# GLA output projection rebuilt as Strassen-Winograd block products for the first four row blocks, with weight combinations prepared during the first layer's down projection

A Trainium2 kernel in Tile, reviewed for correctness before it was run.

## The reference

~~~python
import jax, jax.numpy as jnp
from jax import lax
import numpy as np
D_MODEL = 1024
BATCH = 1
SEQ = 1024
DEPTH = 2
N_MIXERS = 2
NORM_EPS = 1e-5
DILATED_GROUPS = ((128, 1), (512, 4), (2048, 16))
N_GROUPS = len(DILATED_GROUPS)
ATTN_HEADS = 8
HEAD_DIM = D_MODEL // ATTN_HEADS
ATTN_WIDTH = ATTN_HEADS * HEAD_DIM
ATTN_IN = N_GROUPS * 3 * ATTN_WIDTH
ATTN_BLOCK = 128
ROPE_THETA = 10000.0
GLA_HEADS = 4
GLA_KEY_DIM = D_MODEL // 2
GLA_VAL_DIM = D_MODEL
GLA_DK = GLA_KEY_DIM // GLA_HEADS
GLA_DV = GLA_VAL_DIM // GLA_HEADS
GLA_GATE_RANK = 16
GLA_GATE_NORMALIZER = 16.0
GLA_CHUNK = 64
GLA_IN = 2 * GLA_KEY_DIM + 2 * GLA_VAL_DIM + GLA_GATE_RANK
D_FF = 4 * D_MODEL
kernel_name = "hybrid_dilated_attn_gla_sqrelu"
def rmsnorm(x, w):
    xf = x.astype(jnp.float32)
    y = xf * lax.rsqrt(jnp.mean(xf * xf, axis=-1, keepdims=True) + NORM_EPS)
    return (y * w.astype(jnp.float32)).astype(x.dtype)
def rope_tables(seq_len, dim):
    pos = jnp.arange(seq_len, dtype=jnp.float32)
    inv_freq = ROPE_THETA ** (-jnp.arange(0, dim, 2, dtype=jnp.float32) / dim)
    ang = pos[:, None] * inv_freq[None, :]
    return jnp.cos(ang), jnp.sin(ang)
def apply_rope(t, cos, sin):
    tf = t.astype(jnp.float32)
    half = tf.shape[-1] // 2
    t1, t2 = tf[..., :half], tf[..., half:]
    c = cos[None, :, None, :]
    s = sin[None, :, None, :]
    return jnp.concatenate([t1 * c - t2 * s, t2 * c + t1 * s], axis=-1)
def dilated_group_attention(q, k, v, dil, n_back):
    B, S, H, D = q.shape
    L = S // dil
    def to_res(t):
        return t.reshape(B, L, dil, H, D).transpose(0, 2, 3, 1, 4)
    C = min(ATTN_BLOCK, L)
    nb = -(-L // C)
    Lp = nb * C
    K = n_back + C
    qr = jnp.pad(to_res(q), ((0, 0), (0, 0), (0, 0), (0, Lp - L), (0, 0)))
    qr = qr.reshape(B, dil, H, nb, C, D)
    kv_pad = ((0, 0), (0, 0), (0, 0), (n_back, Lp - L), (0, 0))
    kr = jnp.pad(to_res(k), kv_pad)
    vr = jnp.pad(to_res(v), kv_pad)
    idx = jnp.arange(nb)[:, None] * C + jnp.arange(K)[None, :]
    kb = kr[:, :, :, idx, :]
    vb = vr[:, :, :, idx, :]
    s = jnp.einsum('bzhnqd,bzhnkd->bzhnqk', qr, kb)
    qi = jnp.arange(C)[:, None]
    kj = jnp.arange(K)[None, :]
    rel = qi - kj + n_back
    key_idx = jnp.arange(nb)[:, None, None] * C + kj[None] - n_back
    mask = (rel >= 0) & (rel <= n_back) & (key_idx >= 0)
    s = jnp.where(mask, s, -jnp.inf)
    m = jnp.max(s, axis=-1, keepdims=True)
    p = jnp.exp(s - m)
    l = jnp.sum(p, axis=-1)
    o = jnp.einsum('bzhnqk,bzhnkd->bzhnqd', p, vb) / l[..., None]
    lse = m[..., 0] + jnp.log(l)
    o = o.reshape(B, dil, H, Lp, D)[:, :, :, :L]
    o = o.transpose(0, 3, 1, 2, 4).reshape(B, S, H, D)
    lse = lse.reshape(B, dil, H, Lp)[:, :, :, :L]
    lse = lse.transpose(0, 3, 1, 2).reshape(B, S, H)
    return o, lse
def dilated_attention(h, w_in, w_out):
    B, S, _ = h.shape
    qkv = (h @ w_in).reshape(B, S, N_GROUPS, 3, ATTN_HEADS, HEAD_DIM)
    cos, sin = rope_tables(S, HEAD_DIM)
    outs, lses = [], []
    for g, (window, dil) in enumerate(DILATED_GROUPS):
        q = apply_rope(qkv[:, :, g, 0], cos, sin) * (HEAD_DIM ** -0.5)
        k = apply_rope(qkv[:, :, g, 1], cos, sin)
        v = qkv[:, :, g, 2].astype(jnp.float32)
        o_g, lse_g = dilated_group_attention(q, k, v, dil, window // dil)
        outs.append(o_g)
        lses.append(lse_g)
    alpha = jax.nn.softmax(jnp.stack(lses, axis=0), axis=0)
    o = jnp.sum(alpha[..., None] * jnp.stack(outs, axis=0), axis=0)
    return o.reshape(B, S, ATTN_WIDTH).astype(h.dtype) @ w_out
def gla_mixer(h, w_in, w_gate_up, b_gate, norm_w, w_out):
    B, S, _ = h.shape
    nc = S // GLA_CHUNK
    proj = h @ w_in
    s1 = GLA_KEY_DIM
    s2 = 2 * GLA_KEY_DIM
    s3 = s2 + GLA_VAL_DIM
    s4 = s3 + GLA_VAL_DIM
    q, k, v = proj[..., :s1], proj[..., s1:s2], proj[..., s2:s3]
    g_out, gate_lr = proj[..., s3:s4], proj[..., s4:]
    gk = gate_lr @ w_gate_up + b_gate
    log_a = jax.nn.log_sigmoid(gk.astype(jnp.float32)) / GLA_GATE_NORMALIZER
    def chunked(t, d):
        t = t.astype(jnp.float32).reshape(B, nc, GLA_CHUNK, GLA_HEADS, d)
        return t.transpose(0, 3, 1, 2, 4)
    qc = chunked(q, GLA_DK) * (GLA_DK ** -0.5)
    kc = chunked(k, GLA_DK)
    vc = chunked(v, GLA_DV)
    b = jnp.cumsum(chunked(log_a, GLA_DK), axis=-2)
    b_last = b[..., -1:, :]
    q_t = qc * jnp.exp(b)
    k_t = kc * jnp.exp(-b)
    causal = jnp.tril(jnp.ones((GLA_CHUNK, GLA_CHUNK), dtype=bool))
    A = jnp.where(causal, jnp.einsum('bhncd,bhnsd->bhncs', q_t, k_t), 0.0)
    o_intra = jnp.einsum('bhncs,bhnsv->bhncv', A, vc)
    U = jnp.einsum('bhncd,bhncv->bhndv', kc * jnp.exp(b_last - b), vc)
    decay = jnp.exp(b_last[..., 0, :])
    def step(state, inp):
        u, a = inp
        return a[..., None] * state + u, state
    init = jnp.zeros((B, GLA_HEADS, GLA_DK, GLA_DV), jnp.float32)
    _, s_prev = lax.scan(step, init, (jnp.moveaxis(U, 2, 0), jnp.moveaxis(decay, 2, 0)))
    s_prev = jnp.moveaxis(s_prev, 0, 2)
    o = o_intra + jnp.einsum('bhncd,bhndv->bhncv', q_t, s_prev)
    o = o.transpose(0, 2, 3, 1, 4).reshape(B, S, GLA_HEADS, GLA_DV)
    o = rmsnorm(o, norm_w)
    gate = jax.nn.silu(g_out.astype(jnp.float32)).reshape(B, S, GLA_HEADS, GLA_DV)
    o = (o * gate).reshape(B, S, GLA_VAL_DIM).astype(h.dtype)
    return o @ w_out
def sq_relu_mlp(h, w_up, w_down):
    a = jax.nn.relu(h @ w_up)
    return (a * a) @ w_down
def setup_inputs(seed: int = 0) -> dict:
    key = jax.random.key(seed)
    ks = jax.random.split(key, 16)
    n_attn = (DEPTH + 1) // N_MIXERS
    n_gla = DEPTH // N_MIXERS
    def w(k, shape, fan_in):
        return jax.random.normal(k, shape, jnp.float32) * (fan_in ** -0.5)
    def gain(k, shape):
        return 1.0 + 0.02 * jax.random.normal(k, shape, jnp.float32)
    return {
        "x": jax.random.normal(ks[0], (BATCH, SEQ, D_MODEL), jnp.float32),
        "norm_mix_w": gain(ks[1], (DEPTH, D_MODEL)),
        "norm_mlp_w": gain(ks[2], (DEPTH, D_MODEL)),
        "final_norm_w": gain(ks[3], (D_MODEL,)),
        "attn_w_in": w(ks[4], (n_attn, D_MODEL, ATTN_IN), D_MODEL),
        "attn_w_out": w(ks[5], (n_attn, ATTN_WIDTH, D_MODEL), ATTN_WIDTH),
        "gla_w_in": w(ks[6], (n_gla, D_MODEL, GLA_IN), D_MODEL),
        "gla_w_gate_up": w(ks[7], (n_gla, GLA_GATE_RANK, GLA_KEY_DIM), GLA_GATE_RANK),
        "gla_b_gate": 0.02 * jax.random.normal(ks[8], (n_gla, GLA_KEY_DIM), jnp.float32),
        "gla_norm_w": gain(ks[9], (n_gla, GLA_DV)),
        "gla_w_out": w(ks[10], (n_gla, GLA_VAL_DIM, D_MODEL), GLA_VAL_DIM),
        "mlp_w_up": w(ks[11], (DEPTH, D_MODEL, D_FF), D_MODEL),
        "mlp_w_down": w(ks[12], (DEPTH, D_FF, D_MODEL), D_FF),
    }
def reference(x, norm_mix_w, norm_mlp_w, final_norm_w, attn_w_in, attn_w_out,
              gla_w_in, gla_w_gate_up, gla_b_gate, gla_norm_w, gla_w_out,
              mlp_w_up, mlp_w_down):
    for i in range(DEPTH):
        h = rmsnorm(x, norm_mix_w[i])
        j = i // N_MIXERS
        if i % N_MIXERS == 0:
            x = x + dilated_attention(h, attn_w_in[j], attn_w_out[j])
        else:
            x = x + gla_mixer(h, gla_w_in[j], gla_w_gate_up[j], gla_b_gate[j],
                              gla_norm_w[j], gla_w_out[j])
        h = rmsnorm(x, norm_mlp_w[i])
        x = x + sq_relu_mlp(h, mlp_w_up[i], mlp_w_down[i])
    return rmsnorm(x, final_norm_w)
_drawn_inputs = setup_inputs
def setup_inputs(seed=0):
    import zlib
    import numpy as np
    out = dict(_drawn_inputs(seed))
    spreads = {}
    factors = {'norm_mix_w': 2.924,
     'final_norm_w': 9.054,
     'gla_b_gate': 8.0,
     'gla_norm_w': 20.291,
     'norm_mlp_w': 2.728}
    for name, (base, spread) in spreads.items():
        noise = np.random.default_rng([zlib.crc32(name.encode()), seed]).standard_normal(out[name].shape)
        drawn = base * np.exp(spread * noise) if base else spread * noise
        out[name] = __import__('jax').numpy.asarray(drawn.astype(out[name].dtype))
    for name, factor in factors.items():
        out[name] = (out[name] * factor).astype(out[name].dtype)
    return out
~~~

## The kernel before

This version passed the check below.

Parts that the change does not touch are left out, as marked.

~~~python
import math
from collections import deque
from contextlib import ExitStack
import concourse.bass as bass
import concourse.tile as tile
from concourse import mybir
from concourse._compat import with_exitstack
F32 = mybir.dt.float32
F32R = mybir.dt.float32r
BF16 = mybir.dt.bfloat16
U32 = mybir.dt.uint32
U16 = mybir.dt.uint16
AF = mybir.ActivationFunctionType
OP = mybir.AluOpType
AX = mybir.AxisListType
PSUM = bass.MemoryType.PSUM
DRAM = bass.MemoryType.DRAM
P = 128
D = 1024
S = 1024
NB = S // P
KT = D // P
HEADS = 8
HD = 128
AW = HEADS * HD
NG = 3
FF = 4096
EPS = 1e-5
GH = 4
DK = 128
DV = 256
RANK = 16
CH = 64
GNORM = 16.0
NEG = -1e30
RAW = 4
@with_exitstack
def hybrid_trunk(ctx, tc, x, norm_mix, norm_mlp, norm_fin, a_in, a_out, g_in, g_up, g_b, g_nw,
# ... lines 39 to 41 left out
    cst = ctx.enter_context(tc.tile_pool(name="cst", bufs=1))
    wk = ctx.enter_context(tc.tile_pool(name="wk", bufs=1))
    psp = ctx.enter_context(tc.tile_pool(name="psp", bufs=8, space=PSUM))
    drp = ctx.enter_context(tc.tile_pool(name="drp", bufs=1, space=DRAM))
    ctx.enter_context(tc.manual_schedule())
    def h8(shape, dt, name):
        return wk.tile(shape, dt, name=name, tag="h8", bufs=12)
    def k4(shape, dt, name):
        return wk.tile(shape, dt, name=name, tag="k4", bufs=25)
    def t2(shape, dt, name):
        return wk.tile(shape, dt, name=name, tag="t2", bufs=8)
    def r6(shape, name):
        return wk.tile(shape, F32, name=name, tag="r6", bufs=1)
    def sm(shape, name):
        return wk.tile(shape, F32, name=name, tag="sm", bufs=19)
    def bank(name):
        return psp.tile([P, 512], F32, name=name, tag="ps", bufs=8)
# ... lines 59 to 64 left out
    def run_due():
        while True:
# ... lines 67 to 70 left out
            due[1]()
    def tick():
        now[0] += 1
        run_due()
# ... lines 75 to 89 left out
    class Weights:
        def __init__(self):
            self.slots = []
            self.by = []
# ... lines 94 to 100 left out
            self.raws = {}
        def add(self, src, by=None):
            self.slots.append(src)
            self.by.append(by)
# ... lines 105 to 134 left out
        def pump(self):
# ... lines 136 to 140 left out
            if n > 0:
                self.prep(self.second)
        def take(self, n):
            while self.nprep < self.used + n:
                self.prep(dve)
            got = [self.parts.pop(i) for i in range(self.used, self.used + n)]
            self.used += n
            return got
        def free(self, n):
            self.freed += n
    W = Weights()
    def cols(w, c0, n, k0=0, nk=KT):
        return w.rearrange("(kt p) c -> p kt c", p=P)[:, k0:k0 + nk, c0:c0 + n]
    def add_two(w, c0, c1):
        W.add(cols(w, c0, 128))
        W.add(cols(w, c1, 128))
    def add_rows(w, k0, by=None):
        for k in range(2):
            W.add(w[P * (k0 + k):P * (k0 + k + 1), :], by and by(k0 + k))
# ... lines 160 to 166 left out
    ident = cst.tile([P, P], F32, name="ident")
    masks = cst.tile([P, 384], F32, name="masks")
    def load_norm_w(row):
        t = k4([P, D], F32, "wbc")
        sp.dma_start(t, bass.AP(tensor=row.tensor, offset=row.offset, ap=[[0, P], [1, D]]))
        return t
    def mm3(ps, sh, sl, mh, ml, start, stop):
        pe.matmul(ps, sh, mh, start=start, stop=False)
        pe.matmul(ps, sh, ml, start=False, stop=False)
        pe.matmul(ps, sl, mh, start=False, stop=stop)
    def split(hi, lo, src, on_act=True):
        if on_act:
            act.activation(hi, src, AF.Copy)
        else:
            dve.tensor_copy(hi, src)
        dve.tensor_tensor(lo, src, hi.bitcast(F32), op=OP.subtract)
    def rstd_of(ss, n, scale):
        v = sm([P, n], "v")
        y = sm([P, n], "y")
# ... lines 186 to 194 left out
    def row_rstd(rows):
# ... lines 196 to 200 left out
        return rstd_of(ss, n, 1.0 / D)
    def norm_scale(rows, wbc, order=(0, 512), step=512, y=None):
        y = row_rstd(rows) if y is None else y
        xn = [k4([P, D], F32, "xn") for _ in rows]
# ... lines 205 to 209 left out
    def transpose_pair(src, hi, lo):
# ... lines 211 to 214 left out
        split(hi, lo, ps)
    def dense_T(w, hT, half, done, more=None, first=None):
        ps = bank("pd")
        for kt in range(KT):
# ... lines 219 to 230 left out
    class Split:
        def __init__(self, hi, lo):
            self.hi, self.lo = hi, lo
        @staticmethod
# ... lines 235 to 244 left out
    wscr = [drp.tile([4 * P * D], U16, name=f"wscr{p}") for p in range(2)]
    class Halves:
        def __init__(self, xs, wbc, up, spill):
            self.xs, self.wbc, self.up, self.spill = xs, wbc, up, spill
            self.xn, self.y = {}, {}
# ... lines 250 to 271 left out
        def flip(self, p):
            self.place(p)
            for k in range(2):
                o = self.a[p // 2, k][0].bitcast(U16)[:, :, 512 * (p % 2):512 * (p % 2) + 512]
                sp.dma_start(o, wscr[p][512 * 512 * k:512 * 512 * (k + 1)].rearrange("(r c) -> r c", c=512), transpose=True)
        def turn(self, p, pairs=(0, 2, 1, 3)):
            self.place(p)
            xn = self.xn[p]
            for kp in pairs:
# ... lines 281 to 286 left out
                act.activation(dst[:, 2 * (kp % 2):2 * (kp % 2) + 2, 256 * (p % 2):256 * (p % 2) + 256], ps, AF.Copy)
        def split(self, name, src, c, hi, lo):
            h = self.up.h
            if name not in h:
# ... lines 291 to 294 left out
            for x, t, r in pieces(c, src, s.hi, s.lo):
                dve.tensor_tensor(r, x, t.bitcast(F32), op=OP.subtract)
        def combine(self, c, to, x, y, op):
            for t, u, v in pieces(c, to, x, y):
                dve.tensor_tensor(t, u, v, op=op)
# ... lines 300 to 318 left out
        def sum2(self, c):
            self.combine(c, self.s2, self.s1, self.a[0, 0], OP.subtract)
        def middle(self, tb):
            if tb == 5:
                self.turn(1)
            elif tb == 6:
                self.split("a11", self.a[0, 0], 1, self.one, self.one)
                self.split("a12", self.a[0, 1], 1, self.one, self.one)
        def after(self, tb):
            up = self.up
            if tb == 7:
# ... lines 330 to 351 left out
            elif tb == 5:
                up.stage(0, 2)
        def finish(self):
            up, a = self.up, self.a
            P1, P2, P6, P5, P7, P4, P3 = range(7)
            def split(name, src, lo):
                for c in range(2):
                    self.split(name, src, c, self.one, lo)
# ... lines 360 to 432 left out
    NP = FF // 256
    ORDER = ("a12", "a11", "s1", "s2", "s4", "s3", "a22")
    KEEP = ("a11", "a12", "a22", "s1", "s2", "s3", "s4")
    class Up:
        OPERANDS = ("a11", "a12", "s2", "s1", "s3", "a22", "s4")
        flat = 3
        def __init__(self, i):
            self.w = m_up[i]
            self.count = NP
# ... lines 442 to 560 left out
        def squared(self, p, s):
# ... lines 562 to 567 left out
            else:
                self.square(st["c12"])
                self.store(p, 2, st["rb"][:, 1:2, :])
                self.store(p, 1, st["c12"][:, None, :])
        def store(self, p, i, t):
            sp.dma_start(acts[p // 2][i:i + t.shape[1], p % 2].rearrange("i p c -> p i c"), t)
        def sums(self, p):
            st = self.st.pop(p)
            c11, c12, rb = st["c11"], st["c12"], st["rb"]
# ... lines 577 to 584 left out
        def run(self, tail):
# ... lines 586 to 612 left out
            self.add(3, 5)
            self.sums(2)
            self.squared(3, 5)
            self.stage(4, 4)
# ... lines 617 to 619 left out
            for p in range(4, NP):
                for s in range(7):
# ... lines 622 to 628 left out
                    if p < 6 and s == 1:
                        self.squared(p - 1, 6)
                    if s == 1:
                        self.sums(p - 1)
                        self.load(p + 2)
                    if (p, s) == (4, 2):
                        self.add(4, 1)
                    elif s > 0 and not (p < 6 and s == 1):
                        self.done(p, s - 1)
                    if (p, s) == (4, 3):
                        self.squared(4, 1)
                    self.stage(p + 1, s)
                    if p == NP - 1:
                        tail(s)
            self.h.clear()
        def end(self):
            self.done(NP - 1, 6)
            self.sums(NP - 1)
    og = [drp.tile([S, NG, HD + 2], F32, name=f"og{h}") for h in range(HEADS)]
    oscr = drp.tile([S, D], F32, name="oscr")
    yscr = [[drp.tile([4 * P * DV], U16, name=f"yscr{h}_{p}") for p in range(NB // 2)] for h in range(GH - 1)]
    xscr = drp.tile([S, D], F32, name="xscr")
    xmid = drp.tile([S, D], F32, name="xmid")
    acts = [drp.tile([7, 2, P, 512], F32, name=f"acts{m}") for m in range(8)]
    vscr = drp.tile([S, NG, AW], F32, name="vscr")
    gvscr = drp.tile([S, D], F32, name="gvscr")
    ggscr = drp.tile([S, D], F32, name="ggscr")
    class Values:
        STEPS = 14 * NG
        small = False
        ahead = (1,)
        BLOCKS = ((1, 0), (0, 0), (0, 1), (1, 1), (1, 1), None, (1, 0))
        def __init__(self):
            self.h, self.raw, self.kept, self.cut, self.acc, self.c, self.t = {}, {}, {}, {}, {}, {}, {}
        @staticmethod
        def place(n):
            g, r = divmod(n, 14)
            return g, r // 2, r % 2
        def load(self, n):
            if n >= self.STEPS:
                return
            g, q, m = self.place(n)
            if q == 5:
                return
            k, c = self.BLOCKS[q]
            if q in (1, 2):
                t = self.kept[g, q, m] = k4([P, 2, 512], F32, "kept")
            else:
                t = self.raw[n] = k4([P, 2, 512], F32, "raw")
            w, c0 = self.source(g)
            sp.dma_start(t, cols(w, c0 + 512 * c, 512, 4 * k + 2 * m, 2))
        def source(self, g):
            return a_in, g * 3 * AW + 2 * AW
        def prep(self, n):
            if n < self.STEPS:
                self.rounded(n)
                self.remain(n)
        def total(self, n):
            g, q, m = self.place(n)
            sub = lambda o, a, b: dve.tensor_tensor(o, a, b, op=OP.subtract)
            if q in (0, 4):
                t = self.raw.pop(n)
            elif q == 1:
                t = self.kept[g, 1, m]
            elif q == 2:
                t = self.kept[g, 2, m]
                sub(t, t, self.kept[g, 1, m])
            elif q == 3:
                t = self.kept[g, 2, m]
                sub(t, self.raw.pop(n), t)
            elif q == 5:
                t = self.kept.pop((g, 1, m))
                sub(t, self.kept[g, 2, m], t)
            else:
                t = self.raw.pop(n)
# ... lines 704 to 745 left out
        def made(self, c, g, rows, cols):
            sp.dma_start(vscr[rows, g, cols], c)
        def sums(self, n):
            g, q, m = self.place(n)
            if q == 0 and g and m == 0:
# ... lines 751 to 772 left out
    class Mixed(Values):
        STEPS = 28
        small = True
        ahead = ()
        def __init__(self):
            super().__init__()
            self.quad, self.todo, self.open, self.last = {}, deque(), [], []
# ... lines 780 to 848 left out
    pscr = [drp.tile([2 * P * 512], U16, name=f"pscr{n}") for n in range(8)]
    nscr = [0]
    class Attention:
        def __init__(self, g, h, qT, kT):
            self.g, self.h, self.qT, self.kT, self.st = g, h, qT, kT, {}
            self.scr, self.by_dma = {}, False
# ... lines 855 to 862 left out
        def soft(self, j):
# ... lines 864 to 876 left out
            self.st[j] = tile_, self.row
        def turn(self, j):
            tile_, row = self.st[j]
            pt = tile_[:, 0, :].rearrange("p (i k) -> p i k", i=2)
# ... lines 881 to 921 left out
        def values(self, j):
# ... lines 923 to 934 left out
            if j % 2:
# ... lines 936 to 943 left out
                else:
                    sp.dma_start(to.rearrange("(p r) c -> p r c", r=8)[:, 2 * j - 2:2 * j + 2, :], row)
        def plan(self, c, points, turn, values, flip=None):
            self.by_dma = flip is not None and self.g in (0, 2) and self.h < HEADS - 1
            if flip is not None and not self.by_dma:
# ... lines 949 to 962 left out
    class Heads(Up):
        SLOTS = (0, 1, 3, 2, 6, 4, 5)
        flat = HEADS * NG
        def __init__(self, h):
            self.h = h
            self.raw, self.raw1, self.part, self.t, self.st = {}, {}, {}, {}, {}
# ... lines 969 to 979 left out
        def column(self, p, b, half, bank_, e):
# ... lines 981 to 985 left out
            sp.dma_start(w[64:128, :], c[0:64, :])
            def turn():
                sl = slice(512 * half, 512 * half + 512)
                if (p, b) not in self.dst:
# ... lines 990 to 1040 left out
        POINTS = (8, 8, 12, 12), (11, 12, 15, 16), (21, 21, 25, 25), (14, 14, 19, 19)
        SINGLE = (8, 10, 12, 14), (12, 14, 16, 18), (14, 16, 18, 20)
        def follow(self, p, c, points):
# ... lines 1044 to 1048 left out
            a.plan(c, *points)
    def merge_load(h, half, rows=None, groups=slice(0, NG)):
        if rows is None:
            rows = (h8([P, 4, NG, HD + 2], F32, "rows") if h == HEADS - 1 and half else
# ... lines 1053 to 1082 left out
    def merges(h, done):
# ... lines 1084 to 1086 left out
        def start(half):
            part[half] = merge_weights(rows[half])
        def finish(half):
            done(h, half, merge(rows.pop(half), *part.pop(half)))
        return load, start, finish
# ... lines 1092 to 1108 left out
    def merged(h, half, o):
        if h < HEADS - 1:
            sp.dma_start(oscr[512 * half:512 * half + 512, HD * h:HD * h + HD].rearrange("(b p) c -> p b c", p=P), o)
        else:
            def last():
                t_head(h, half, o)
                reached.add((0, half))
# ... lines 1116 to 1121 left out
    def halved(y, scr):
# ... lines 1123 to 1125 left out
        pool.dma_start(scr.rearrange("(b p c) -> p b c", b=2, p=P), part.rearrange("p (b c) -> p b c", b=2))
    def flip_gla(t, h, p):
        sp.dma_start(t.rearrange("p k t -> p (k t)").bitcast(U16).rearrange("p (k r) -> p k r", k=2),
                     yscr[h][p].rearrange("(r c) -> r c", c=DV), transpose=True)
    def ahead_k4(p):
        t = k4([P, 4, 256], F32, "ol")
        for h in range(2):
# ... lines 1133 to 1540 left out
    class Turned:
        def __init__(self, o, src_x, flipped=False):
            self.o, self.n, self.src_x, self.loaded, self.flipped = o, 0, src_x, set(), flipped
            self.xs = []
            self.t = ([h8([P, 2, S], F32R, "oTh") for _ in range(2)], [h8([P, 2, S], F32R, "oTl") for _ in range(2)])
        def load_x(self, tb):
            if tb < NB and tb not in self.loaded:
                self.loaded.add(tb)
                while len(self.xs) < 4:
                    self.xs.append(h8([P, 2, D], F32, "xs"))
                sp.dma_start(self.xs[tb // 2][:, tb % 2, :], self.src_x[128 * tb:128 * tb + 128, :])
        def turn(self, p):
            if self.n == p < 4:
                self.n += 1
# ... lines 1555 to 1563 left out
    for p in range(heads.count):
# ... lines 1565 to 1578 left out
        heads.run_head(p)
    def drain_to(mark):
        while mark not in reached:
            steps.popleft()()
# ... lines 1583 to 1603 left out
    tail()
    def out_proj(layer, wbc_row, o, up):
        oT, xs, load_x = o.t, o.xs, o.load_x
        load_x(0)
# ... lines 1608 to 1611 left out
        w = W.take(4)
        def add_block(tb, lhs, w, n, quiet=False, woven=False):
            last = tb == NB - 1 and n == 1
            ps = bank("pd")
            for k in range(4):
# ... lines 1617 to 1619 left out
                if last:
                    W.free(1)
                if woven and k % 2:
                    steps.popleft()()
            xx = xs[tb // 2][:, tb % 2, 512 * n:512 * n + 512]
            if woven:
                tick()
            dve.tensor_tensor(xx, ps, xx, op=OP.add)
            if quiet:
                W.pump()
            elif not woven:
                tick()
        for tb in range(NB):
            if not layer and tb == 1:
                o.turn(1)
            if tb % 2 == 0:
                if layer or tb:
                    o.turn(tb // 2 + 1)
                if layer and tb < 4:
                    o.o.append(ahead_k4(tb // 2 + 2))
            load_x(tb + 2)
            if tb == (NB - 4 if layer else 3):
                W.limit = 6
            if tb == NB - 1:
                W.limit = 8
            for n in range(2):
                add_block(tb, lambda k: tuple(t[k // 2][:, k % 2, 128 * tb:128 * tb + 128] for t in oT), w, n,
                          layer == 0 and tb == NB - 1 and n == 1, layer == 0 and tb + n == 0)
        drain_to((layer, 0))
        W.limit = 5
        w = W.take(4)
        wbc = load_norm_w(wbc_row)
        st = Halves(xs, wbc, up, xmid)
        for tb in range(NB):
            if tb == 2:
                drain_to((layer, 1))
            for n in range(2):
                if n:
                    st.middle(tb)
                add_block(tb, lambda k: tuple(t[:, k % 2, 128 * (tb % 4):128 * (tb % 4) + 128]
                                              for t in oT1[tb // 4, k // 2]), w, n)
            st.after(tb)
        oT1.clear()
        rate[0] = 1
        st.finish()
    class Down:
        def __init__(self, i, next_norm, spill):
            self.w = m_down[i].rearrange("(m j k p) c -> m k p j c", j=2, k=2, p=P)
            self.next_norm, self.spill = next_norm, spill
            self.sin, self.raw, self.cut = {}, {}, {}
            self.br, self.tc, self.xs = [], [], [None] * 4
            self.acc = {}
            self.fin = {}
        def fetch(self, n):
            if n < 56:
                q, m = divmod(n, 8)
                t = self.sin[n] = k4([P, 2, 512], F32, "sin")
                sp.dma_start(t, acts[m][KEEP.index(ORDER[q])].rearrange("j p c -> p j c"))
        def load(self, n):
            if n >= 56:
                return
            q, m = divmod(n, 8)
            if q == 5:
                return
            k, c = ((1, 0), (0, 0), (0, 1), (1, 1), (1, 1), None, (1, 0))[q]
            if q in (1, 2):
                kept = self.br if q == 1 else self.tc
                if m % 2 == 0:
                    kept.append(h8([P, 4, 512], F32, "kept"))
                t = kept[m // 2][:, 2 * (m % 2):2 * (m % 2) + 2, :]
            else:
                t = self.raw[n] = k4([P, 2, 512], F32, "raw")
            sp.dma_start(t, self.w[m, k][:, :, 512 * c:512 * c + 512])
        def prep(self, n):
            if n >= 56:
                return
            q, m = divmod(n, 8)
            kept = lambda x: x[m // 2][:, 2 * (m % 2):2 * (m % 2) + 2, :]
            sub = lambda o, a, b: dve.tensor_tensor(o, a, b, op=OP.subtract)
            if q in (0, 4):
                t = self.raw.pop(n)
            elif q == 1:
                t = kept(self.br)
            elif q == 2:
                t = kept(self.tc)
                sub(t, t, kept(self.br))
            elif q == 3:
                t = kept(self.tc)
                sub(t, self.raw.pop(n), t)
            elif q == 5:
                t = kept(self.br)
# ... lines 1711 to 1720 left out
        def product(self, n, blocks=range(4)):
            q, m = divmod(n, 8)
            s = "BABABAB"[q]
            fresh = q in (0, 1, 2, 6)
            if fresh and m == 0:
                self.acc[s] = [bank("p" + s) for _ in range(4)]
            sh, sl, th, tl = self.cut[n]
            for k in range(2):
                for t in blocks:
                    c = slice(128 * t, 128 * t + 128)
                    for v, (a, b) in enumerate(((sh, th), (sh, tl), (sl, th))):
                        pe.matmul(self.acc[s][t], a[:, k, c], b[:, k, :], start=fresh and m + k + v == 0,
                                  stop=m == 7 and k == 1 and v == 2, skip_group_check=True)
        def add(self, s, half, t, n):
            tb = 4 * half + t
            x = self.xs[tb // 2][:, tb % 2, 512 * n:512 * n + 512]
            dve.tensor_tensor(x, self.acc[s][t], x, op=OP.add)
        def load_x(self, p):
            self.xs[p] = h8([P, 2, D], F32, "xs")
            sp.dma_start(self.xs[p], xmid[256 * p:256 * p + 256, :].rearrange("(i p) d -> p i d", p=P))
        def early(self, s):
            if s < 4:
                self.load(s)
            if s < 5:
                self.fetch(s)
            if s == 4:
                self.prep(0)
            elif s == 6:
                self.prep(1)
                self.load(4)
        def run(self):
            ADDS = (None, ("B", 0, 0), ("A", 0, 0), ("B", 1, 1), ("A", 0, 1), ("B", 0, 1), ("A", 1, 0))
            for n in range(54):
                q, m = divmod(n, 8)
                if q and m < 4:
                    s, half, c = ADDS[q]
                    self.add(s, half, m, c)
                    if q == 6:
                        self.add(s, half, m, 1)
                self.prep(n + 2)
                self.fetch(n + 5)
                self.load(n + 5)
                if n in (1, 3, 10, 12):
                    self.load_x((1, 3, 10, 12).index(n))
                self.hook(n)
                self.product(n)
                tick()
        def rows(self, tb):
            return self.xs[tb // 2][:, tb % 2, :]
        def hook(self, n):
            if n == 40:
                self.wbc = load_norm_w(self.next_norm)
            if self.spill is not None:
                if n == 46:
                    self.mixed = Mixed()
                    self.hs = Halves(self.xs, self.wbc, self.mixed, self.spill)
                    self.hs.norm(0)
                elif n == 47:
                    self.hs.send(0)
                elif n == 49:
                    self.hs.norm(1)
                    self.hs.flip(0)
                elif n == 50:
                    self.hs.send(1)
                elif n >= 52:
                    if n == 52:
                        self.hs.flip(1)
                    for k in range(2):
                        self.mixed.load(2 * (n - 52) + k)
            elif 44 <= n < 48:
                tb = n - 44
                o = k4([P, D], F32, "fin")
                y = row_rstd([self.rows(tb)])
                dve.scalar_tensor_tensor(o, self.rows(tb), y[:, 0:1], self.wbc, op0=OP.mult, op1=OP.mult)
                sp.dma_start(out[0, 128 * tb:128 * tb + 128, :], o)
            elif n >= 52:
                for t in (2 * (n - 52), 2 * (n - 52) + 1):
                    ss, o = self.fin[t] = sm([P, 8], "ss"), k4([P, D], F32, "fin")
                    self.square(t, 512, 512, 1)
                    self.weigh(t, 512, 512)
                    dve.tensor_scalar(ss[:, 3:4], ss[:, 1:2], 1.0 / D, EPS, op0=OP.mult, op1=OP.add)
                    dve.tensor_scalar(ss[:, 4:5], ss[:, 3:4], -0.5, None, op0=OP.mult)
        def between(self, t):
            hs, mixed = self.hs, self.mixed
            if t == 0:
                mixed.rounded(0)
                hs.cut("a12", 0)
                mixed.remain(0)
            elif t == 1:
                hs.rstd(2)
                hs.cut("a12", 1)
                mixed.prep(1)
            elif t == 2:
# ... lines 1814 to 1853 left out
        def run_end(self):
# ... lines 1855 to 1872 left out
            if self.spill is None:
                self.polished(3)
                self.scaled(3, 1)
                self.scaled(3, 0)
    def mlp(i, up, next_norm, spill):
        d = Down(i, next_norm, spill)
        up.run(d.early)
# ... lines 1880 to 1977 left out
    def gla_unit(h, V, G, q_m, k_m, q_s, kd, dec):
# ... lines 1979 to 1998 left out
        def o_step(b):
# ... lines 2000 to 2010 left out
            def scaled():
                r = rstd_of(ss, 2, 1.0 / DV)
                for k in range(2):
                    dve.scalar_tensor_tensor(y[:, k, :], po[k], r[:, k:k + 1], G[:, b - 1 + k, :],
                                             op0=OP.mult, op1=OP.mult)
                if h == GH - 1:
                    head3[b // 2] = y
                else:
                    later(1, lambda: halved(y, yscr[h][b // 2]))
# ... lines 2020 to 2024 left out
        def pair(b):
            for i in range(2):
                o_step(b + i)
            for i in range(2):
                if b + 1 + i < NB:
                    u_step(b + 1 + i)
        def pause():
            pass
        steps.append(start)
        for p in range(NB // 2):
            def s(p=p):
                if h == GH - 1:
                    head2[p] = load_y(p)
                pair(2 * p)
            steps.append(s)
            if p in ((0, 2) if h < GH - 1 else (0,)):
                steps.append(pause)
            elif h == GH - 1 and p < 3:
                steps.append(lambda p=p - 1: t_y(p))
        if h == GH - 1:
            steps.append(lambda: reached.add((1, 0)))
            for p in (2, 3):
                steps.append(pause)
                steps.append(lambda p=p: t_y(p))
            steps.append(lambda: reached.add((1, 1)))
    head2, head3 = {}, {}
    def load_y(p):
        t = t2([P, 2, DV], F32, "yl")
        flip_gla(t, GH - 2, p)
        return t
    def t_y(p):
        hi, lo = second(p // 2, 0)
        sl = slice(256 * (p % 2), 256 * (p % 2) + 256)
        split(hi[:, :, sl], lo[:, :, sl], head2.pop(p))
        y = head3.pop(p)
        t_half1(p, 1, [y[:, i, :] for i in range(2)])
    def gates(h, half, dec):
        eb = k4([P, 2, 512], F32, "eb")
        es = t2([P, 512], F32, "es")
        a = t2([P, 512], F32, "ga")
        m = t2([P, 512], F32, "gmn")
        ch = lambda t: t.rearrange("p (b c s) -> p c b s", c=2, s=CH)
        e_q, e_k, e_s, a_c, m_c = ch(eb[:, 0, :]), ch(eb[:, 1, :]), ch(es), ch(a), ch(m)
        def exp(o, t, sign):
            act.activation(o, t, AF.Exp, scale=sign / GNORM)
        def first():
            ps = bank("pg")
            pe.matmul(ps, gu[:, DK * h:DK * h + DK], lrT[:, 512 * half:512 * half + 512], start=True, stop=True)
            act.activation(a, ps, AF.Abs, bias=bgate[:, h:h + 1])
            dve.tensor_scalar(m, ps, bgate[:, h:h + 1], 0.0, op0=OP.add, op1=OP.min)
            act.activation(a, a, AF.Exp, scale=-1.0)
            act.activation(a, a, AF.Ln, bias=1.0)
            dve.tensor_tensor(m, m, a, op=OP.subtract)
        def second():
            dve.tensor_tensor_scan(a, reset, m, 0.0, op0=OP.mult, op1=OP.add)
            end = [a_c[:, c, :, CH - 1:CH].to_broadcast([P, 4, CH]) for c in range(2)]
            dve.tensor_tensor(m_c[:, 0], a_c[:, 0], end[0], op=OP.subtract)
            dve.tensor_tensor(m_c[:, 1], end[1], a_c[:, 1], op=OP.subtract)
        def third():
            exp(e_q[:, 1], a_c[:, 1], 1.0)
# ... lines 2085 to 2092 left out
            dve.tensor_tensor(d[:, 2, :], d[:, 0, :], d[:, 1, :], op=OP.mult)
        first()
        later(2, second)
        later(3, third)
        return eb, es
    ready = {}
    def start_gates(n):
        if n < 2 * GH:
            h, half = divmod(n, 2)
            if half == 0:
                ready[h] = (sm([P, 3, NB], "dec"), {})
            ready[h][1][half] = gates(h, half, ready[h][0])
    def gla_keys(h):
        dec, got = ready[h]
        w = W.take(2)
        q_m = k4([P, NB, P], F32, "q_m")
        k_m = k4([P, NB, P], F32, "k_m")
        q_s = k4([P, NB, P], F32, "q_s")
        kd = k4([P, NB, DK], F32, "kd")
        for half in range(2):
            eb, es = got.pop(half)
            bl = slice(4 * half, 4 * half + 4)
            d = [dec[:, c, bl].unsqueeze(2).to_broadcast([P, 4, CH]) for c in range(2)]
            bs = lambda t: t.rearrange("p (b s) -> p b s", s=P)
            def k_done(ps, bl=bl, eb=eb, es=es, d=d):
                kdT = t2([P, 4, P], F32, "kdT")
                dve.tensor_tensor(k_m[:, bl, :], bs(ps), bs(eb[:, 1, :]), op=OP.mult)
                dve.tensor_tensor(kdT[:, :, :CH], k_m[:, bl, :CH], d[1], op=OP.mult)
                dve.tensor_tensor(kdT[:, :, CH:], bs(ps)[:, :, CH:], bs(es)[:, :, CH:], op=OP.mult)
                def kd_T():
                    pk = bank("pk").rearrange("p (b d) -> p b d", d=DK)
                    for i in range(4):
                        pe.transpose(pk[:, i, :], kdT[:, i, :], ident)
                    act.activation(kd[:, bl, :], pk, AF.Copy)
                later(3 if h + half == 0 else 2, kd_T)
            def q_done(ps, bl=bl, eb=eb, es=es, d=d):
                dve.scalar_tensor_tensor(q_m[:, bl, :], bs(ps), DK ** -0.5, bs(eb[:, 0, :]), op0=OP.mult, op1=OP.mult)
                dve.tensor_tensor(q_s[:, bl, CH:], q_m[:, bl, CH:], d[0], op=OP.mult)
                dve.scalar_tensor_tensor(q_s[:, bl, :CH], bs(ps)[:, :, :CH], DK ** -0.5, bs(es)[:, :, :CH],
                                         op0=OP.mult, op1=OP.mult)
            late = h + half == 0
            if not late:
                start_gates(2 * h + half + 1)
            if h == GH - 1 and half:
                ol.extend(ahead_k4(p) for p in range(2))
                W.limit = 6
            dense_T(w[0], hT, half, k_done, None, late and (lambda: start_gates(1)))
            if h == GH - 1 and half:
                turn1.append(Turned(ol, xscr, True))
            dense_T(w[1], hT, half, q_done, half and (lambda: [(t.turn(0), t.load_x(0), t.load_x(1)) for t in turn1]))
        W.free(2)
        return q_m, k_m, q_s, kd, dec[:, 2, :]
    ol, turn1 = [], []
    hT = gla_values()
    W.take(1)
    AM = k4([P, NB, P], F32, "AM")
    pool.memset(AM, 0.0)
    lg = h8([P, S + 512], F32R, "lg")
    lrT, gu = lg[:6 * RANK, :S], lg[:6 * RANK, S:]
    mid, last = slice(2 * RANK, 4 * RANK), slice(4 * RANK, 6 * RANK)
    act.activation(gu, gup, AF.Copy)
    dve.tensor_tensor(gu[mid], gup[mid], gu[mid].bitcast(F32), op=OP.subtract)
    for half in range(2):
        ps = bank("pd")
        for kt in range(KT):
            if half and kt == 4:
                start_gates(0)
            for n, t in enumerate(hT[half][kt // 4].parts(kt % 4)):
                pe.matmul(ps[:6 * RANK, :], W.both[:, kt, :], t, start=kt + n == 0, stop=kt + n == KT)
            if kt == 3 + half:
                tick()
        l = lrT[:, 512 * half:512 * half + 512]
        act.activation(l, ps[:6 * RANK, :], AF.Copy)
        dve.tensor_tensor(l[last], ps[last, :], l[last].bitcast(F32), op=OP.subtract)
        tick()
    W.free(1)
    W.limit = 4
    for h in range(GH):
        rows = []
        later(3, lambda: rows.extend((load_head(gvscr, h, "V"), load_head(ggscr, h, "gG"))))
        got = gla_keys(h)
        gla_unit(h, *rows, *got)
    W.limit = 5
    up = Up(1)
    out_proj(1, norm_mlp[1], turn1[0], up)
    mlp(1, up, norm_fin, None)
_INS = ["x", "norm_mix_w", "norm_mlp_w", "final_norm_w", "attn_w_in", "attn_w_out", "gla_w_in",
        "gla_w_gate_up", "gla_b_gate", "gla_norm_w", "gla_w_out", "mlp_w_up", "mlp_w_down"]
def _tables():
    import numpy as np
    inv = (10000.0 ** (-np.arange(0, HD, 2, dtype=np.float64) / HD)).astype(np.float32)
    ang = (np.arange(S, dtype=np.float32)[:, None] * inv[None, :]).astype(np.float32)
    cos, sin = np.cos(ang).T, np.sin(ang).T
    tab = np.empty((P, 2, S), np.float32)
    tab[:64, 0], tab[64:, 0] = cos, cos
    tab[:64, 1], tab[64:, 1] = sin, -sin
    q = np.arange(P)[:, None]
    k = np.arange(256)[None, :]
    msk = np.zeros((P, 384), np.float32)
    rel = P + q - k
    msk[:, :256] = np.where((rel >= 0) & (rel <= P), 0.0, NEG)
    m = np.arange(P)[None, :]
    msk[:, 256:] = np.where((m <= q) & ((q - m) % 2 == 0), 0.0, NEG)
    s, c = np.arange(P)[:, None], np.arange(P)[None, :]
    gmask = (s <= c).astype(np.uint32)
    return {"tab": tab, "msk": msk, "gmask": gmask, "ident": np.eye(P, dtype=np.float32)}
def kernel(**inputs):
    import numpy as _np
    import concourse.bacc as _bacc
    import concourse.tile as _tile
    from concourse import mybir as _mybir
    from concourse.bass_utils import run_bass_kernel_spmd as _run
    nc = _bacc.Bacc("TRN2", target_bir_lowering=False, num_devices=1, dynamic_dma_scratch_size=1024)
    arrays, args = {}, []
    given = [(n, _np.ascontiguousarray(inputs[n])) for n in _INS] + list(_tables().items())
    for name, a in given:
        arrays[f"in_{name}_dram"] = a
        args.append(nc.dram_tensor(f"in_{name}_dram", a.shape, _mybir.dt.from_np(a.dtype), kind="ExternalInput").ap())
    args.append(nc.dram_tensor("out_0_dram", (1, S, D), F32, kind="ExternalOutput").ap())
# ... lines 2212 to 2216 left out
~~~

## The change

The GLA output projection spends fewer matmuls on the first 512 tokens by using seven block products per 256-token pair instead of eight. The weight combinations T1, T3, T2 and the negated T4 are scaled by the norm weight, split into hi and lo parts and stored in `tscr` during the first layer's `Down.run`; `load_t` brings them back later. The last four row blocks keep the plain three-pass product. Their first-half weights run first, while the last GLA head finishes, and the block products follow once heads 2 and 3 are turned for token pairs 0 and 1.

~~~diff
--- before.py
+++ after.py
@@ -652,8 +652,9 @@
     acts = [drp.tile([7, 2, P, 512], F32, name=f"acts{m}") for m in range(8)]
     vscr = drp.tile([S, NG, AW], F32, name="vscr")
     gvscr = drp.tile([S, D], F32, name="gvscr")
     ggscr = drp.tile([S, D], F32, name="ggscr")
+    tscr = drp.tile([2, 4, 4, P, 512], F32, name="tscr")
     class Values:
         STEPS = 14 * NG
         small = False
         ahead = (1,)
@@ -1661,8 +1662,182 @@
             st.after(tb)
         oT1.clear()
         rate[0] = 1
         st.finish()
+    class Late:
+        def __init__(self, o, src_x):
+            self.o, self.src_x, self.xs = o, src_x, []
+            self.t = [h8([P, 4, 512], F32R, name) for name in ("oTh", "oTl")]
+        def load_x(self, tb):
+            while len(self.xs) < 4:
+                self.xs.append(h8([P, 2, D], F32, "xs"))
+            sp.dma_start(self.xs[tb // 2][:, tb % 2, :], self.src_x[128 * tb:128 * tb + 128, :])
+        def turn(self, i):
+            sl = slice(256 * i, 256 * i + 256)
+            for k in (slice(0, 2), slice(2, 4)):
+                split(self.t[0][:, k, sl], self.t[1][:, k, sl], self.o[i][:, k, :])
+    def out_proj_blocks(wbc_row, o, up):
+        xs = o.xs
+        op, sums, r1, acc, tw = {}, {}, {}, {}, {}
+        W.limit = 4
+        w = [W.take(4)]
+        def residual(tb, n):
+            return xs[tb // 2][:, tb % 2, 512 * n:512 * n + 512]
+        def add(tb, n, ps):
+            x = residual(tb, n)
+            dve.tensor_tensor(x, ps, x, op=OP.add)
+        def rows(tb, n, lhs):
+            ps = bank("pd")
+            sl = slice(512 * n, 512 * n + 512)
+            for k in range(4):
+                a, b = lhs(k)
+                wh, wl = w[0][k]
+                mm3(ps, a, b, wh[:, sl], wl[:, sl], k == 0, k == 3)
+            add(tb, n, ps)
+            tick()
+        def load_t(*js):
+            for j in js:
+                tw[j] = [h8([P, 4, 512], F32R, name) for name in ("twh", "twl")]
+                for i, t in enumerate(tw[j]):
+                    pool.dma_start(t, tscr[i, j].rearrange("k p c -> p k c"))
+        def quad(q, name):
+            src = r1[q] if name in ("a11", "a21") else head2[q]
+            c = 128 * (name[1] == "2")
+            return src[:, :, c:c + 128]
+        def total(q, name):
+            x, y, f = {"s1": ("a21", "a22", OP.add), "s2": ("s1", "a11", OP.subtract),
+                       "s3": ("a11", "a21", OP.subtract), "s4": ("a12", "s2", OP.subtract)}[name]
+            got = lambda n: sums[q, n] if n[0] == "s" else quad(q, n)
+            t = sums[q, name] = sums[q, "s2"] if name == "s4" else t2([P, 4, 128], F32, name)
+            dve.tensor_tensor(t, got(x), got(y), op=f)
+        def cut(q, name):
+            src = sums[q, name] if name[0] == "s" else quad(q, name)
+            t = op[q, name] = k4([P, 2, 4, 128], F32R, "op")
+            split(t[:, 0], t[:, 1], src)
+        def product(q, name, b, first, last=True):
+            if first:
+                acc[q, b] = bank("p" + b)
+            ps, e = acc[q, b], op.pop((q, name))
+            if name in ("a11", "a12", "s4"):
+                sl = slice(512, 1024) if name == "s4" else slice(0, 512)
+                wk = [tuple(t[:, sl] for t in p) for p in w[0]]
+            else:
+                j = {"s1": 0, "s3": 1, "s2": 2, "a22": 3}[name]
+                wk = [tuple(t[:, k, :] for t in tw[j]) for k in range(4)]
+            for k in range(4):
+                for v, (x, y) in enumerate(((0, 0), (0, 1), (1, 0))):
+                    pe.matmul(ps, e[:, x, k, :], wk[k][y], start=first and k + v == 0, stop=k == 3 and v == 2,
+                              skip_group_check=True)
+        def put(q, b, *to):
+            for i, n in to:
+                add(2 * q + i, n, acc[q, b])
+        late = lambda tb: lambda k: tuple(t[:, k, 128 * (tb - 4):128 * (tb - 4) + 128] for t in o.t)
+        rows(4, 0, late(4))
+        load_t(2)
+        o.turn(1)
+        o.load_x(6)
+        rows(4, 1, late(4))
+        r1[0] = ahead_k4(0)
+        o.load_x(7)
+        rows(5, 0, late(5))
+        load_t(1)
+        rows(5, 1, late(5))
+        r1[1] = ahead_k4(1)
+        o.load_x(0)
+        o.load_x(1)
+        rows(6, 0, late(6))
+        cut(0, "a11")
+        rows(6, 1, late(6))
+        cut(1, "a11")
+        o.load_x(2)
+        o.load_x(3)
+        rows(7, 0, late(7))
+        drain_to(("r2", 0))
+        total(0, "s1")
+        total(0, "s2")
+        W.limit = 6
+        rows(7, 1, late(7))
+        cut(0, "s2")
+        product(0, "a11", "X", True)
+        drain_to(("r2", 1))
+        total(1, "s1")
+        total(1, "s2")
+        cut(1, "s2")
+        tick()
+        product(1, "a11", "X", True)
+        W.free(4)
+        W.limit = 5
+        load_t(0)
+        put(0, "X", (0, 0))
+        total(0, "s3")
+        cut(0, "s3")
+        tick()
+        product(0, "s2", "X", False)
+        put(1, "X", (0, 0))
+        total(1, "s3")
+        cut(1, "s3")
+        tick()
+        product(1, "s2", "X", False)
+        load_t(3)
+        put(0, "X", (0, 1))
+        cut(0, "s1")
+        tick()
+        product(0, "s3", "X", False)
+        put(1, "X", (0, 1))
+        w[0] = W.take(4)
+        wbc = load_norm_w(wbc_row)
+        st = Halves(xs, wbc, up, xmid)
+        cut(0, "a12")
+        total(0, "s4")
+        tick()
+        product(1, "s3", "X", False)
+        put(0, "X", (1, 0), (1, 1))
+        cut(0, "a22")
+        tick()
+        product(0, "s1", "V", True)
+        put(1, "X", (1, 0), (1, 1))
+        cut(0, "s4")
+        tick()
+        product(0, "a12", "Y", True)
+        put(0, "V", (1, 1))
+        cut(1, "s1")
+        tick()
+        product(0, "a22", "Z", True)
+        put(0, "Y", (0, 0))
+        cut(1, "a12")
+        total(1, "s4")
+        tick()
+        product(0, "s4", "V", False)
+        put(0, "Z", (1, 0))
+        cut(1, "a22")
+        tick()
+        product(1, "s1", "V", True)
+        put(0, "V", (0, 1))
+        cut(1, "s4")
+        st.after(1)
+        tick()
+        product(1, "a12", "Y", True)
+        put(1, "V", (1, 1))
+        tick()
+        product(1, "a22", "Z", True)
+        put(1, "Y", (0, 0))
+        st.after(2)
+        tick()
+        product(1, "s4", "V", False)
+        put(1, "Z", (1, 0))
+        put(1, "V", (0, 1))
+        drain_to((1, 1))
+        for tb in range(4, NB):
+            for n in range(2):
+                if n:
+                    st.middle(tb)
+                rows(tb, n, lambda k: tuple(t[:, k % 2, 128 * (tb % 4):128 * (tb % 4) + 128] for t in oT1[1, k // 2]))
+                if tb == 4 and n == 0:
+                    st.after(3)
+            st.after(tb)
+        W.free(4)
+        oT1.clear()
+        st.finish()
     class Down:
         def __init__(self, i, next_norm, spill):
             self.w = m_down[i].rearrange("(m j k p) c -> m k p j c", j=2, k=2, p=P)
             self.next_norm, self.spill = next_norm, spill
@@ -1762,10 +1937,45 @@
                 self.load(n + 5)
                 if n in (1, 3, 10, 12):
                     self.load_x((1, 3, 10, 12).index(n))
                 self.hook(n)
+                if self.spill is not None:
+                    self.block_sums(n)
                 self.product(n)
                 tick()
+        def block_sums(self, n):
+            q, m = divmod(n, 8)
+            k = q - 1
+            if not 0 <= k < 4:
+                return
+            if n == 9:
+                self.gw = sm([P, 2], "gw")
+                sp.dma_start(self.gw, g_nw[0].rearrange("(j p) -> p j", p=P))
+            sub = lambda o, x, y: dve.tensor_tensor(o, x, y, op=OP.subtract)
+            by = lambda: self.gw[:, k % 2:k % 2 + 1]
+            def store(i, src):
+                hi, lo = (k4([P, 2, 512], F32R, name) for name in ("th", "tl"))
+                for h, l, t in src(hi, lo):
+                    act.activation(h, t, AF.Copy, scale=by())
+                    dve.scalar_tensor_tensor(l, t, by(), h.bitcast(F32), op0=OP.mult, op1=OP.subtract)
+                for j, t in enumerate((hi, lo)):
+                    sp.dma_start(tscr[j, 2 * i:2 * i + 2, k].rearrange("j p c -> p j c"), t.bitcast(F32))
+            if m == 2:
+                self.ab = [k4([P, D], F32, "ab") for _ in range(2)]
+                for j, t in enumerate(self.ab):
+                    sp.dma_start(t, g_out[P * (k + 4 * j):P * (k + 4 * j) + P, :])
+            elif m == 4:
+                a, b = self.ab
+                u = self.u = k4([P, 2, 512], F32, "u")
+                sub(u[:, 0, :], a[:, 512:], a[:, :512])
+                sub(u[:, 1, :], b[:, 512:], a[:, 512:])
+                sub(a[:, 512:], b[:, 512:], u[:, 0, :])
+                sub(b[:, :512], b[:, :512], a[:, 512:])
+            elif m == 5:
+                store(0, lambda hi, lo: [(hi, lo, self.u)])
+            elif m == 6:
+                a, b = self.ab
+                store(1, lambda hi, lo: [(hi[:, 0, :], lo[:, 0, :], a[:, 512:]), (hi[:, 1, :], lo[:, 1, :], b[:, :512])])
         def rows(self, tb):
             return self.xs[tb // 2][:, tb % 2, :]
         def hook(self, n):
             if n == 40:
@@ -2048,12 +2258,25 @@
                 steps.append(lambda p=p: t_y(p))
             steps.append(lambda: reached.add((1, 1)))
     head2, head3 = {}, {}
     def load_y(p):
+        if p < 2:
+            t = k4([P, 4, DV], F32, "r2")
+            flip_gla(t[:, :2, :], GH - 2, p)
+            return t
         t = t2([P, 2, DV], F32, "yl")
         flip_gla(t, GH - 2, p)
         return t
     def t_y(p):
+        if p < 2:
+            y = head3.pop(p)
+            ps = bank("pT").rearrange("p (k t) -> p k t", k=2)
+            for k in range(2):
+                for i in range(2):
+                    pe.transpose(ps[:, k, 128 * i:128 * i + 128], y[:, i, 128 * k:128 * k + 128], ident)
+            act.activation(head2[p][:, 2:, :], ps, AF.Copy)
+            reached.add(("r2", p))
+            return
         hi, lo = second(p // 2, 0)
         sl = slice(256 * (p % 2), 256 * (p % 2) + 256)
         split(hi[:, :, sl], lo[:, :, sl], head2.pop(p))
         y = head3.pop(p)
@@ -2133,14 +2356,14 @@
             late = h + half == 0
             if not late:
                 start_gates(2 * h + half + 1)
             if h == GH - 1 and half:
-                ol.extend(ahead_k4(p) for p in range(2))
+                ol.extend(ahead_k4(p) for p in (2, 3))
                 W.limit = 6
             dense_T(w[0], hT, half, k_done, None, late and (lambda: start_gates(1)))
             if h == GH - 1 and half:
-                turn1.append(Turned(ol, xscr, True))
-            dense_T(w[1], hT, half, q_done, half and (lambda: [(t.turn(0), t.load_x(0), t.load_x(1)) for t in turn1]))
+                turn1.append(Late(ol, xscr))
+            dense_T(w[1], hT, half, q_done, half and (lambda: [(t.turn(0), t.load_x(4), t.load_x(5)) for t in turn1]))
         W.free(2)
         return q_m, k_m, q_s, kd, dec[:, 2, :]
     ol, turn1 = [], []
     hT = gla_values()
@@ -2173,9 +2396,9 @@
         got = gla_keys(h)
         gla_unit(h, *rows, *got)
     W.limit = 5
     up = Up(1)
-    out_proj(1, norm_mlp[1], turn1[0], up)
+    out_proj_blocks(norm_mlp[1], turn1[0], up)
     mlp(1, up, norm_fin, None)
 _INS = ["x", "norm_mix_w", "norm_mlp_w", "final_norm_w", "attn_w_in", "attn_w_out", "gla_w_in",
         "gla_w_gate_up", "gla_b_gate", "gla_norm_w", "gla_w_out", "mlp_w_up", "mlp_w_down"]
 def _tables():
~~~

## The check

The check is the build for the chip, then a run in the instruction-level simulator with its race detector on. The run must end, and the outputs must be finite and agree with the reference within bounds. The ways it can end:

A. it passes
B. a data race: two accesses to the same memory (SBUF, PSUM or DRAM) that nothing orders, a PSUM bank conflict among them
C. a semaphore race: a wait that different increments can meet, or an increment or clear that is not ordered with a wait and can change what the wait sees
D. deadlock or hang: instructions wait on each other for ever, whether the build finds the cycle, the simulator stops, or the run times out
E. NaN or inf turns up in an output or on the way
F. wrong values: finite, but they differ from the reference by more than the check allows
G. a read of memory that was never written or still holds another tile's data, or an access out of bounds
H. the build refuses the kernel: no space, an operand or instruction that the hardware rules do not allow, or a check of the builder such as low-precision accumulation
I. the chip stops the program with an error

## The review, before the run

**Algebra.** `block_sums` forms u0 = B12−B11 (T1), u1 = B22−B12 (T3), then a = B22−T1 (T2) and b = B21−T2 (−T4). `store(0)` fills `tscr` indices 0 and 1 and `store(1)` fills 2 and 3. This matches `{"s1": 0, "s3": 1, "s2": 2, "a22": 3}`.
- X holds P1, then P1+P6, then U3. It is put to C11, then C12, then C21 and C22.
- V holds P5 (to C22), then P5+P3 (to C12). Y goes to C11. Z is A22·(−T4) and goes to C21.
- All four outputs are complete. `gw[:, k % 2]` suits both row k and row k+4.
- `a11` uses the first `W.take(4)`; `a12` and `s4` use the second. Every `cut` precedes its `product`.

**PSUM.** Each accumulator owns a full bank. `start` is set only on the first matmul, and later products continue after a `stop` with `skip_group_check=True`, as `Down.product` already does. The DVE read in `put` and the next PE write share the tile, so Tile orders them.

**Reads before writes.** `ahead_k4(2)` and `ahead_k4(3)` now run in `gla_keys(3)`, half 1, and need `yscr[1][3]`.
- Head 1 has seven steps. The gate delays imply at least two ticks per `dense_T`, so about eight per `gla_keys`.
- Head 1 therefore ends within `gla_keys(2)`, before this read.
- `head2[p]` gets `[:, :2]` from the flip and `[:, 2:]` from ACT before `reached.add(("r2", p))`. `drain_to` guards both pairs.

**h8, 12 slots.** The peak comes before `rows(7, 1)`: V and G 2, `oTh`/`oTl` 2, `xs` 4, `tw[2]` 2, `tw[1]` 2, which is exactly 12. `load_t(0)` follows the last use of `o.t`. `load_t(3)` follows the last use of `tw[2]`.

**k4, 25 slots.**
- In `Down`, `cut` takes 12, `sin` 3 and `raw` up to 3. `block_sums` adds at most 5 (`ab`, `u`, `th`, `tl`), giving 23, provided the hidden weight prefetch holds little there.
- In the projection, before `rows(7, 1)`, `AM` 1, `q_s` 1, `Sb` 1, W 8, raws 4, `r1` 2, `r2` 2 and `op` 2 make 21. Head 3's last step then frees three, and preparing two more weights adds four, which makes 22.

**t2, 8 slots, least trusted.** At `total(0, "s3")` four sums are live (`s1` and `s2` of both pairs), plus `yl` for p = 2 and 3.
- If the hidden `y` tiles are also t2, two more make eight, and `s3` is a ninth.
- The `t_y(2)` that frees `y` comes two ticks later in program order.
- Its last reader should be PE transposes. PE reaches them after `product(0, "s2")`, whose operands are all ready, so it does not wait for the blocked DVE. The likely result is a stall, not a cycle.
- `s4` reuses the `s2` tile, and `s3` of pair 0 is dead before `s3` of pair 1.

**Norm hooks.** Every put to rows 0 and 1 precedes `st.after(1)`. `st.after(2)` runs while row 2 still lacks `V`; that is safe only if it works on pair 0, which its body (not shown) has to confirm. `st.after(3)` follows every put of pair 1. `middle` acts only at 5 and 6, and both calls are kept.

**Builder rules.**
- `load_t` reads float32 into float32r, a cast. The Trainium skill's DMA page allows casts only from GpSimd, and `pool.dma_start` is used.
- The store bitcasts to F32, so SP does no cast.
- Each load has 512 runs of 2 KB, about 33 descriptors per engine. The reduced scratch should hold that.
- A `Copy` activation with a per-partition scale is ordinary.

**Semaphores and numerics.** Tile makes all semaphores, and `tscr` is a tracked DRAM tile. One Winograd level with hi/lo three-pass products matches the precision used elsewhere.

Chances: A 67%, B 2%, C 1%, D 14%, E 1%, F 5%, G 4%, H 5%, I 1%.

Forecast: A.

## The result

The version passed the check. It also gave the right result on a Trainium2 chip.

## Which parts matter

Each of these was run through the same check:

- the change without its part at lines 1766 to 2052 (from `self.product(n)`) of the kernel before: was refused by the build ("AssertionError: activation free size mismatch: AP[0] has 0 elements per partition, AP[1] has 512 elements per partition /   line 1696, in rows: tick() /   line 77, in tick: steps.popleft()()")

## Why

**Turned head 2 and 3 tiles.** The run with a part left out decides this place.
- The left-out range, counted from the printed hunks, takes in `block_sums`, its call and the `if p < 2` branch of `load_y`. It leaves the new branch of `t_y`.
- `head2[p]` then falls back to `t2([P, 2, DV], F32, "yl")`, and `head2[p][:, 2:, :]` is empty. The refusal says so: "AP[0] has 0 elements per partition, AP[1] has 512".
- In the full change, `k4([P, 4, DV], F32, "r2")` gives four blocks of 256 columns. The flip fills two of them and ACT the other two.
- `reached.add(("r2", p))` comes after the copy, and `drain_to(("r2", 0))` precedes `total(0, "s1")`.

**Weight combinations.** `tscr` is written only under `if self.spill is not None`, and layer 1 passes `None`. It is read through `load_t` a layer later, as a tile of the DRAM pool.
- Both sides index it as (hi or lo, combination, k, p, c).
- The hi/lo parts are float32r. The store uses `t.bitcast(F32)` on SP, and the load back casts on `pool.dma_start`.
- The ablation stopped at the shape error, so it says nothing about `tscr`.

**Block algebra.** X becomes P1, P1+P6, then P1+P6+P7. V becomes P5, then P5+P3. Y is P2 and Z is A22·(B21−T2). The `put` targets give all four outputs. Each `put` of X precedes the next `product` into X in code. Moving one later would have added a wrong partial sum to the residual, a finite error.

**Weights.** `product(1, "a11")` is the last reader of the first set. `W.free(4)` follows it, and `w[0]` is replaced before `a12` and `s4` use it.

**t2, 8 slots.** At `total(0, "s3")`, four sums and `yl` for p = 2 and 3 hold six slots. If the hidden `y` tiles share the tag and both are written by then, they fill the other two, and `s3` waits for `y` of p = 2. That tile's reader is `t_y(2)`.
- Head 3's queue is start, s0, pause, s1, `t_y(0)`, s2, `t_y(1)`, s3, mark, pause, `t_y(2)`.
- Without the part, `t_y(0)` was called from `tick()` in `rows`. So it ran in one of the seven `rows` ticks before `drain_to(("r2", 0))`, not in the drain.
- With one step per tick and nothing of head 2 left, it is the fifth. `t_y(2)` then falls on the tick after `cut(1, "s3")`, just before `product(1, "s2")`.
- PE can therefore reach its transposes while DVE waits at `total(0, "s3")`. That is a stall, provided that `t_half1` (not shown) reads `y` with PE transposes and nothing later.

One step later it would be a cycle under those assumptions (not run):
- In code order, DVE has `total(0, "s3")`, then `put(1, "X", (0, 0))`. PE has `product(1, "s2")`, then the transposes of `t_y(2)`.
- DVE would wait for the transposes. PE would wait in `product(1, "s2")` for the `put` behind the blocked DVE instruction.

**Not settled.** The tag of `y`, the moment of its first write, `t_half1`, most of `tick`, the weight prefetch and most of `Halves.after` are not shown. The pass shows that the whole fits. It does not show how many slots or ticks were to spare.

## On a chip

The version gave the right result on a Trainium2 chip, which closes correctness for that run but says nothing about speed. The Trainium skill's page "PSUM — Partial Sum Buffer" says that stale written-bits persist between kernels and that a mistake there raises no error; the code meets this with `start=first and k + v == 0` on a whole bank per accumulator.

## The review in hindsight

The forecast of A was right. The steps that carried it were the check of the seven products against their `put` targets and the slot counts per tag. The review also named both halves of `head2[p]` and the drains that guard them, and the run without the part failed at exactly that pairing.

One step is left unshown, at the place it trusted least. It wrote that PE reaches the transposes "after `product(0, "s2")`, whose operands are all ready" and called a stall likely, which agrees with the count above. It gave "two ticks later" but did not show the count of head 3's step queue. It also did not mention that `product(1, "s2")` depends on a `put` behind the blocked DVE instruction. Which side of that product `t_y(2)` falls on separates a stall from a cycle. The printed `steps.append` lines would have allowed the count, given one step per tick.

## What to carry to other kernels

When work is moved between deferred steps and straight-line code, write out the step queue against the ticks and see on which side of each blocking instruction a slot-freeing step falls. When a tile's shape depends on an index in its producer, check that every consumer branches on the same index: here a branch missing in the loader was refused as an empty slice. When weight operands pass through DRAM as float32 and return as float32r, issue the load from GpSimd, since the Trainium skill's page "DMA: Bandwidth & Descriptors" allows casts only there.
